# A change to a kernel

A Trainium2 kernel in raw Bass. Each change is traced through the code before it is run; then its result is given, and at the end why.

## The inputs

From the reference program:

~~~python
D_MODEL = 1024
BATCH = 1
SEQ = 256
DEPTH = 2
D_MIX = D_MODEL
GROUP_W = D_MIX // 4
MLA_HEADS = 4
MLA_NOPE = 64
MLA_ROPE = 32
MLA_V = GROUP_W // MLA_HEADS
MLA_Q_LORA = 192
MLA_KV_LORA = 128
ML_HEADS = 4
ML_DH = GROUP_W // ML_HEADS
ML_CHUNK = 64
SC_CH = GROUP_W
SC_WIDTH = 3
DF_HEADS = 4
DF_V = GROUP_W // DF_HEADS
DF_DK = DF_V // 2
Q_BLOCK = 128
ROPE_THETA = 10000.0
N_EXPERTS = 16
N_GROUPS = 4
E_PER_GROUP = N_EXPERTS // N_GROUPS
TOPK_GROUPS = 1
TOP_K = 2
D_EXPERT = 256
DN_ALPHA = (2 * DEPTH) ** 0.25
DN_BETA = (8 * DEPTH) ** -0.25
LN_EPS = 1e-5
RMS_EPS = 1e-6
IN_SIZES = (
    MLA_Q_LORA, MLA_KV_LORA, MLA_ROPE,
    GROUP_W, GROUP_W, GROUP_W, ML_HEADS, ML_HEADS, GROUP_W,
    SC_CH, SC_CH, SC_CH,
    2 * DF_HEADS * DF_DK, 2 * DF_HEADS * DF_DK, DF_HEADS * DF_V,
)
IN_COLS = sum(IN_SIZES)
kernel_name = "hybrid_mla_mlstm_conv_diffattn_grouped_moe"
_drawn_inputs = setup_inputs
def setup_inputs(seed: int = 0) -> dict:
    key = jax.random.key(seed)
    ks = iter(jax.random.split(key, 32))
    f32 = jnp.float32
    L = DEPTH
    def nrm(shape, scale):
        return jax.random.normal(next(ks), shape, f32) * scale
    def gain(shape):
        return 1.0 + nrm(shape, 0.02)
    return {
        "x": nrm((BATCH, SEQ, D_MODEL), 1.0),
        "c": nrm((BATCH, D_MODEL), 1.0),
        "w_ada": nrm((L, D_MODEL, 6 * D_MODEL), 0.5 * D_MODEL ** -0.5),
        "b_ada": nrm((L, 6 * D_MODEL), 0.02),
        "w_in": nrm((L, D_MODEL, IN_COLS), D_MODEL ** -0.5),
        "mla_g_q": gain((L, MLA_Q_LORA)),
        "mla_g_kv": gain((L, MLA_KV_LORA)),
        "mla_w_uq": nrm((L, MLA_Q_LORA, MLA_HEADS * (MLA_NOPE + MLA_ROPE)), MLA_Q_LORA ** -0.5),
        "mla_w_ukv": nrm((L, MLA_KV_LORA, MLA_HEADS * (MLA_NOPE + MLA_V)), MLA_KV_LORA ** -0.5),
        "ml_b_i": nrm((L, ML_HEADS), 0.1),
        "ml_b_f": jnp.linspace(3.0, 6.0, ML_HEADS, dtype=f32)[None, :] + nrm((L, ML_HEADS), 0.1),
        "sc_w": nrm((L, SC_WIDTH, SC_CH), SC_WIDTH ** -0.5),
        "df_lq1": nrm((L, DF_DK), 0.1),
        "df_lk1": nrm((L, DF_DK), 0.1),
        "df_lq2": nrm((L, DF_DK), 0.1),
        "df_lk2": nrm((L, DF_DK), 0.1),
        "df_g": gain((L, DF_V)),
        "w_out": nrm((L, D_MIX, D_MODEL), DN_BETA * D_MIX ** -0.5),
        "ln1_g": gain((L, D_MODEL)),
        "ln1_b": nrm((L, D_MODEL), 0.02),
        "w_router": nrm((D_MODEL, N_EXPERTS), D_MODEL ** -0.5),
        "b_router": nrm((N_EXPERTS,), 0.01),
        "w1": nrm((L, N_EXPERTS, D_MODEL, D_EXPERT), D_MODEL ** -0.5),
        "w3": nrm((L, N_EXPERTS, D_MODEL, D_EXPERT), D_MODEL ** -0.5),
        "w2": nrm((L, N_EXPERTS, D_EXPERT, D_MODEL), DN_BETA * D_EXPERT ** -0.5),
        "ln2_g": gain((L, D_MODEL)),
        "ln2_b": nrm((L, D_MODEL), 0.02),
    }
def setup_inputs(seed=0):
    import zlib
    import numpy as np
    out = dict(_drawn_inputs(seed))
    spreads = {}
    factors = {'mla_g_q': 8.0,
     'mla_g_kv': 8.0,
     'mla_w_uq': 2.813,
     'ml_b_i': 3.382,
     'df_lq1': 5.457,
     'df_lk1': 4.554,
     'df_lq2': 8.0,
     'df_lk2': 6.02,
     'df_g': 8.0}
    for name, (base, spread) in spreads.items():
        noise = np.random.default_rng([zlib.crc32(name.encode()), seed]).standard_normal(out[name].shape)
        drawn = base * np.exp(spread * noise) if base else spread * noise
        out[name] = __import__('jax').numpy.asarray(drawn.astype(out[name].dtype))
    for name, factor in factors.items():
        out[name] = (out[name] * factor).astype(out[name].dtype)
    return out
~~~

## The kernel

This version passes the check below. Parts that the changes do not touch are left out, as marked.

~~~python
import math
from contextlib import ExitStack
import concourse.bass as bass
import numpy as np
from concourse import mybir
F32 = mybir.dt.float32
BF16 = mybir.dt.bfloat16
I32 = mybir.dt.int32
ENG = mybir.EngineType
ALU = mybir.AluOpType
ACT = mybir.ActivationFunctionType
AX = mybir.AxisListType
P = 128
D = 1024
S = 256
NT = S // P
KC = D // P
DEPTH = 2
Q_LORA, KV_LORA, ROPE, NOPE = 192, 128, 32, 64
QK = NOPE + ROPE
NH = 4
DV = 64
DK = 32
GW = 256
N_EXP, N_GRP = 16, 4
F_EXP = 256
ALPHA = (2 * DEPTH) ** 0.25
LN_EPS = 1e-5
RMS_EPS = 1e-6
NEG = -1e30
W_IN_TILES = [(0, 256, "a"), (256, 96, "a2"), (2152, 256, "dq"), (2408, 256, "dk"), (2664, 256, "dv"),
              (1120, 264, "gates_o"), (864, 256, "mv"), (352, 256, "mq"), (608, 256, "mk"),
              (1384, 256, "cb"), (1640, 256, "cc"), (1896, 256, "ch")]
NW_IN = len(W_IN_TILES)
W_WIDTH = 264
W_SLOTS = 4
W_OUT_TILES = 4
W_TILES = NW_IN + W_OUT_TILES
E_SLOTS = 6
ADA_W = 1024
ADA_SLOTS = 3
ADA_COLS = 6 * D
ADA_TILES = KC * ADA_COLS // ADA_W
# ... lines 44 to 49 stand in the diff
C_GQ, C_GKV, C_DFG, C_L, C_BI, C_BF, C_SC = 0, 192, 320, 384, 512, 513, 514
N_CUR = 520
K_COS, K_SIN, K_PRIO, K_LI = 0, 2 * ROPE, 4 * ROPE, 4 * ROPE + N_EXP
# ... lines 53 to 76 left out
def build(nc, a, out):
    ctx = ExitStack()
    with ctx:
        def sb(name, shape, dt=F32):
            return ctx.enter_context(nc.sbuf_tensor(name, shape, dt))
        def sem(name):
            return ctx.enter_context(nc.semaphore(name))
        bank = [ctx.enter_context(nc.psum_tensor(f"bank{i}", [P, 512], F32)) for i in range(8)]
# ... lines 85 to 88 left out
        x_sb = sb("x_sb", [P, NT, D])
        uT = sb("uT", [P, KC, S])
        ln_gb = sb("ln_gb", [P, 2, D])
        gate_row = sb("gate_row", [P, 2, D])
# ... lines 93 to 100 left out
        w_rt = sb("w_rt", [P, KC, N_EXP])
        b_rt = sb("b_rt", [P, N_EXP])
        c_col = sb("c_col", [P, KC])
        mcol = sb("mcol", [P, 2, 2, KC])
        st = sb("st", [P, NT, 2, 6])
        mv = sb("mv", [P, NT, 2])
        var = sb("var", [P, 8])
        rstd = sb("rstd", [P, 8])
        neg_half = sb("neg_half", [P, 8])
# ... lines 110 to 131 left out
        tmp = sb("tmp", [P, 2 * D])
# ... lines 133 to 144 left out
        score = sb("score", [P, NT, N_EXP])
        gates = sb("gates", [P, NT, N_EXP])
        rt = sb("rt", [P, 320])
        group_bf = sb("group_bf", [P, NT, N_GRP], BF16)
        before_bf = sb("before_bf", [P, P], BF16)
        ones_bf = sb("ones_bf", [P, P], BF16)
        path = sb("path", [1, 1], I32)
        ident = ident_mask[:, 0:P]
# ... lines 153 to 159 left out
        xn = tmp[:, :].rearrange("p (t n) -> p t n", t=NT)
# ... lines 161 to 170 left out
        uTs, yg, silu, sgate, hT, gmove = [arena[:, moe_at[q]:moe_at[q + 1]] for q in range(len(MOE_WORDS))]
        uTs = uTs.rearrange("p (k s) -> p k s", k=KC)
        yg = yg.rearrange("p (g n) -> p g n", g=N_GRP)
        silu, sgate, hT, gmove = [b.rearrange("p (s n) -> p s n", s=2) for b in (silu, sgate, hT, gmove)]
        to_slot = uT[:, 0:4, :].rearrange("p k s -> p (k s)").rearrange("p (t n) -> p t n", t=NT)
        from_slot = uT[:, 4:8, :].rearrange("p k s -> p (k s)").rearrange("p (t n) -> p t n", t=NT)
        def pair_rows(ap, n):
            return ap.unsqueeze(2).to_broadcast([P, ap.shape[1], n])
# ... lines 179 to 188 left out
        w_in_sem = [sem(f"w_loaded{i}") for i in range(W_SLOTS)]
        w_free = sem("w_free")
        e_in_sem = [sem(f"e_loaded{i}") for i in range(E_SLOTS)]
        up_free = sem("up_free")
        down_free = sem("down_free")
        ada_in_sem = [sem(f"ada_loaded{i}") for i in range(ADA_SLOTS)]
# ... lines 195 to 200 stand in the diff
        out_done = sem("out_done")
        layer_sems = []
        def lsem(name):
            s = sem(name)
            layer_sems.append(s)
            return s
# ... lines 207 to 209 left out
        mod_cols, mcol_ready = lsem("mod_cols"), lsem("mcol_ready")
        var_ready, rstd_ready, xn_ready = lsem("var_ready"), lsem("rstd_ready"), lsem("xn_ready")
        xt_done, ut_act, ut_dve = lsem("xt_done"), lsem("ut_act"), lsem("ut_dve")
# ... lines 213 to 225 left out
        y_ready, y_t, y_out_act, y_out_dve, conv_ready = (lsem("y_ready"), lsem("y_t"), lsem("y_out_act"),
                                                          lsem("y_out_dve"), lsem("conv_ready"))
        mix_done, ln1_used = lsem("mix_done"), lsem("ln1_used")
        logits, score_ready = lsem("logits"), lsem("score_ready")
# ... lines 230 to 239 stand in the diff
        last_layer_sem = max(s.num for s in layer_sems)
# ... lines 241 to 247 left out
        def _(sp):
# ... lines 249 to 286 left out
            with sp.Fori(0, DEPTH) as l:
# ... lines 288 to 298 left out
                with sp.Fori(1, N_EXP // 2 - 1) as i:
                    for j in range(2):
                        with sp.If(l < DEPTH - 1):
                            load_next_ada(l, i + 1, j)
# ... lines 303 to 309 stand in the diff
            nc.gpsimd.memset(mod_acc[:, 2 * D:], 0.0).then_inc(acc_zero, 1)
            nc.gpsimd.memset(ones_bf[:], 1.0).then_inc(setup, 1)
            nc.gpsimd.memset(ones[:], 1.0).then_inc(setup, 1)
            nc.gpsimd.memset(zeros_bf[:], 0.0).then_inc(setup, 1)
            nc.gpsimd.memset(ones_s[:], 1.0)
# ... lines 315 to 334 stand in the diff
                nc.gpsimd.sem_clear(range(first_layer_sem, last_layer_sem + 1))
                nc.gpsimd.sem_inc(layer_go, 1)
        @block.scalar
        def _(act):
# ... lines 339 to 341 left out
            nc.scalar.activation(c_col[:], c_col[:], ACT.Silu).then_inc(c_ready, 1)
# ... lines 343 to 355 stand in the diff
                def row_param(c0, name, n):
                    param(cur[:, c0:c0 + n], a[name][bass.ds(l, 1), :].to_broadcast([P, n]))
# ... lines 358 to 370 left out
# ... lines 371 to 377 stand in the diff
                    "dq": lambda t: (zD[:, t, 0:256], DK ** -0.5), "dk": lambda t: (zD[:, t, 256:512], 1.0),
                    "dv": lambda t: (zD[:, t, 512:768], 1.0), "mv": lambda t: (m_v[:, t, :], 1.0),
# ... lines 380 to 437 left out
                for m in range(NMAP):
# ... lines 439 to 448 left out
                    else:
# ... lines 450 to 456 left out
                        nc.scalar.activation(decay[:, h % 2, P:384], src[:, P:384], ACT.Exp,
                                             bias=nr_em[:, 0, 1, h:h + 1]).then_inc(decay_ready, 1)
# ... lines 459 to 462 left out
                for n, (b, c0) in enumerate(((4, 0), (5, 6), (6, 2))):
# ... lines 464 to 481 stand in the diff
                    def silu_out(g, j):
                        act.wait_ge(h_done, 4 * g + j + 1)
                        act.wait_ge(h_ready, 4 * g + j + 1)
                        nc.scalar.activation(silu[:, j % 2, :], bank[j % 2][:, 0:S], ACT.Silu).then_inc(silu_done, 1)
# ... lines 486 to 500 left out
                with act.If(crowded > 0):
                    with act.Fori(0, N_EXP // 2) as i:
                        for s in range(4):
                            act.wait_ge(h_done, 4 * i + s + 1)
# ... lines 505 to 513 stand in the diff
            V = nc.vector
            chain = [0]
            def link(ins):
                chain[0] += 1
                ins.then_inc(v, 1)
                dve.wait_ge(v, chain[0])
            def ada_step(slot, slot_round, k_col, m):
                dve.wait_ge(ada_in_sem[slot], 16 * slot_round)
                part = mod_acc[:, m * ADA_W:(m + 1) * ADA_W]
                V.scalar_tensor_tensor(out=part, in0=ada_ring[slot][:], scalar=k_col, in1=part,
                                       op0=ALU.mult, op1=ALU.add).then_inc(ada_free, 1)
            dve.wait_ge(ident_in, 16)
# ... lines 526 to 549 stand in the diff
                V.tensor_copy(mcol[:, cols, 0, :], bank[b][:, 0:KC])
                V.tensor_scalar(mcol[:, cols, 1, :], bank[b][:, KC:2 * KC], 1.0, None, ALU.add).then_inc(mcol_ready, 1)
                dve.wait_ge(mcol_ready, cols + 1)
            def rotate(src, dst, heads, dst_heads=None):
# ... lines 554 to 562 left out
                link(V.tensor_tensor(r2[:, :, :, h:ROPE], src[:, :, :, 0:h], table(K_SIN, h, ROPE), ALU.mult))
                if dst_heads:
# ... lines 565 to 595 stand in the diff
# ... lines 596 to 599 left out
# ... lines 600 to 606 stand in the diff
                            dve.wait_ge(acc_bias_rest, 16)
                            nc.vector.sem_inc(tick, 1)
# ... lines 609 to 616 left out
                for t in range(NT):
                    for q, (c0, n) in enumerate(((0, Q_LORA), (Q_LORA, KV_LORA))):
                        z = zA[:, t, c0:c0 + n]
# ... lines 620 to 631 stand in the diff
                        ins = V.scalar_tensor_tensor(out=z, in0=z, scalar=rstd[:, 2 * t + q:2 * t + q + 1],
                                                     in1=cur[:, g:g + n], op0=ALU.mult, op1=ALU.mult)
                ins.then_inc(lat_ready, 1)
                for q in range(2):
                    c0 = C_L + 2 * q * DK
# ... lines 637 to 712 left out
                def diff_y():
# ... lines 714 to 725 left out
                    for t in range(NT):
                        om = o[t].rearrange("p (h two) d -> p h two d", two=2)
                        link(V.tensor_tensor(od[:, t * NH:(t + 1) * NH, :], om[:, :, 0, :], om[:, :, 1, :], ALU.add))
                    sq = tmp[:, 1536:2048].rearrange("p (g d) -> p g d", g=NT * NH)
# ... lines 730 to 736 stand in the diff
# ... lines 737 to 784 left out
                with dve.If(l < DEPTH - 1):
                    dve.wait_ge(acc_bias, 16 * (l + 2))
                    nc.vector.sem_inc(tick, 1)
# ... lines 788 to 801 stand in the diff
                pair = rt[:, 32:80].rearrange("p (g e) -> p g e", e=6)
                gs, gm, ge = rt[:, 80:88], rt[:, 88:90], rt[:, 90:98]
                gst, get = gs.rearrange("p (t g) -> p t g", t=NT), ge.rearrange("p (t g) -> p t g", t=NT)
                ms = rt[:, 98:130]
                one = [rt[:, 130:162], rt[:, 162:194]]
# ... lines 807 to 811 left out
                def te(ap):
                    return ap.rearrange("p (t e) -> p t e", t=NT)
# ... lines 814 to 823 left out
                link(V.tensor_tensor(get, get, pair_rows(gm, N_GRP), ALU.is_equal))
# ... lines 825 to 849 stand in the diff
                with dve.If(crowded < 1):
                    for t in range(NT):
                        for g in range(N_GRP):
                            ins = V.tensor_scalar(to_slot[:, t, g * CAP:(g + 1) * CAP], const[:, K_IOTA:K_IOTA + CAP],
# ... lines 854 to 859 stand in the diff
                                                  to_slot[:, t, g * CAP:(g + 1) * CAP] if isinstance(g, int) else
# ... lines 861 to 875 left out
                    def group_out(g):
                        dve.wait_ge(yg_done, g + 2)
                        V.tensor_copy(yg[:, g, 512:1024], bank[5][:, :]).then_inc(yg_dve, 1)
# ... lines 879 to 888 stand in the diff
                    with dve.Fori(0, N_GRP - 1) as g:
# ... lines 890 to 898 left out
                    for j in range(4):
                        hidden(N_GRP - 1, j)
                        if j < 2:
# ... lines 902 to 907 stand in the diff
# ... lines 908 to 923 left out
# ... lines 924 to 930 stand in the diff
            nc.tensor.sem_inc(w_free, W_SLOTS)
            nc.tensor.sem_inc(up_free, 2)
            nc.tensor.sem_inc(down_free, 2)
# ... lines 934 to 937 left out
            def then_free(mm):
                if owed:
                    mm.then_inc(owed.pop(), 1)
                return mm
            def mod_col(b, section, j):
                for k in range(KC):
# ... lines 944 to 959 stand in the diff
                w = w_ring[n % W_SLOTS]
                dst = bank[4 + step % 4]
                if half == 0:
                    pe.wait_ge(w_in_sem[n % W_SLOTS], 16 * (l * (W_TILES // W_SLOTS) + n // W_SLOTS + 1))
                if step >= 4:
                    pe.wait_ge(z_out, step - 3)
                for k in range(KC):
# ... lines 967 to 973 stand in the diff
                        mm = pe.matmul(dst[:, 0:width], uT[:, k, half * P:(half + 1) * P], w[:, k, 0:width],
# ... lines 975 to 1114 left out
            def turn_y(n):
# ... lines 1116 to 1119 left out
                for c in range(2):
                    for t in range(NT):
# ... lines 1122 to 1154 stand in the diff
                    for q in range(2):
                        pe.wait_ge(e_in_sem[3 * j + q], 16 * (l * (N_EXP // 2) + i + 1))
# ... lines 1157 to 1168 left out
            def expert_down(l, i, s):
# ... lines 1170 to 1179 left out
                            mm.then_inc(up_free, 1)
# ... lines 1181 to 1198 stand in the diff
                    for t in range(NT):
# ... lines 1200 to 1202 left out
            def group_up(l, g, j, first=False):
# ... lines 1204 to 1206 left out
                for q in range(2):
                    w = e_ring[3 * (j % 2) + q][:].rearrange("p (k f) -> p k f", k=KC)
# ... lines 1209 to 1215 stand in the diff
                            if q == 0 and c == 0 and k == 0 and not first:
# ... lines 1217 to 1231 left out
            def group_down(l, g, j, last=False):
# ... lines 1233 to 1245 left out
                mm.then_inc(yg_done if last else down_free, 1)
# ... lines 1247 to 1265 stand in the diff
                for n in range(NW_IN):
# ... lines 1267 to 1280 left out
                for m in range(NMAP + 3):
# ... lines 1282 to 1285 left out
                    if m >= 3:
# ... lines 1287 to 1296 stand in the diff
                last = N_EXP // 2 - 1
# ... lines 1298 to 1351 left out
~~~

## The check

Each version is built for the chip and then run in the instruction-level simulator with its race detector on. The run must end, and the outputs must be finite and agree with the reference within bounds. A version can fail by a data race, a semaphore race, a deadlock, NaN or inf, wrong values, a read of memory that it has not written, or a refusal by the build. The simulator fills memory that was never written with NaN and refuses most reads of bytes that still belong to an earlier tile. The race detector takes semaphore waits and drains, with what follows from them, as order. Queue order serves between TensorE's matmuls and transposes, except in the row-tile case below; on another engine it does not order a compute instruction's write after an earlier compute instruction's read, whatever the distance. It also counts as data races, when nothing orders them, two engines on one PSUM bank and 32-partition quadrant, reads included; two matmuls from different row tiles of one tiling mode into one bank and quadrant; and two Pool instructions in which different Q7 cores both read or both write the same 16 partitions, the cores being counted from each operand's start partition. A wait on an engine's compute instruction covers its earlier compute instructions. Most reads of SBUF or PSUM bytes last written under another tensor's name are refused, padding included.

## Change 1, to the kernel above

~~~diff
--- before.py
+++ after.py
@@ -44,6 +44,7 @@
 ADA_FIRST = KC * 2 * D // ADA_W
 ADA_BETWEEN = {n: range(3 * (n - 1), min(3 * n, ADA_TILES - ADA_FIRST)) for n in range(1, NW_IN)}
 ADA_AHEAD = 4
+COUNTS = 64
 CAP = P
 MOE_WORDS = (N_GRP * KC * CAP, N_GRP * D, 2 * S, 2 * S, 2 * S, 2 * S)
 N_ARENA = 11080
@@ -195,6 +196,8 @@
         ada_free = sem("ada_free")
         small_in = sem("small_in")
         ln_in = sem("ln_in")
+        entry_var, entry_rstd, entry_ready = sem("entry_var"), sem("entry_rstd"), sem("entry_ready")
+        entry_chain = sem("entry_chain")
         layer_fin = sem("layer_fin")
         layer_go = sem("layer_go")
         tick = sem("tick")
@@ -230,10 +233,10 @@
         diag_ready, g_ready, h_done, silu_done, h_ready, y_step, sg_done = (
             lsem("diag_ready"), lsem("g_ready"), lsem("h_done"), lsem("silu_done"), lsem("h_ready"),
             lsem("y_step"), lsem("sg_done"))
-        moe_done = lsem("moe_done")
+        moe_done, x_done = lsem("moe_done"), lsem("x_done")
         group_ready, ranks, path_ready, to_slot_ready = (lsem("group_ready"), lsem("ranks"), lsem("path_ready"),
                                                          lsem("to_slot_ready"))
-        sorted_done, us_act, us_dve = lsem("sorted_done"), lsem("us_act"), lsem("us_dve")
+        sorted_done, us_act = lsem("sorted_done"), lsem("us_act")
         turned_back, from_act, from_dve = lsem("turned_back"), lsem("from_act"), lsem("from_dve")
         yg_done, yg_act, yg_dve = lsem("yg_done"), lsem("yg_act"), lsem("yg_dve")
         first_layer_sem = min(s.num for s in layer_sems)
@@ -303,7 +306,7 @@
                         load_expert(l, i, j)
                 for j in range(2):
                     load_expert(l, N_EXP // 2 - 1, j)
-            sp.wait_ge(out_done, 16)
+            sp.wait_ge(out_done, 16 * NT)
         @block.gpsimd
         def _(pool):
             nc.gpsimd.memset(mod_acc[:, 0:2 * D], 0.0).then_inc(acc_zero, 1)
@@ -315,20 +318,28 @@
             nc.gpsimd.memset(neg_half[:], -0.5).then_inc(setup, 1)
             nc.gpsimd.sem_inc(layer_go, 1)
             pool.wait_ge(setup, 4)
-            def root(n, width):
+            def root(n, cols):
                 pool.wait_ge(var_ready, n)
-                nc.gpsimd.tensor_tensor(rstd[:, 0:width], var[:, 0:width], neg_half[:, 0:width],
-                                        ALU.pow).then_inc(rstd_ready, 1)
+                nc.gpsimd.tensor_tensor(rstd[:, cols], var[:, cols], neg_half[:, cols], ALU.pow).then_inc(rstd_ready, 1)
+            def entry_root(n, t):
+                pool.wait_ge(entry_var, n)
+                nc.gpsimd.tensor_tensor(rstd[:, t:t + 1], var[:, t:t + 1], neg_half[:, t:t + 1],
+                                        ALU.pow).then_inc(entry_rstd, 1)
+            for t in range(NT):
+                entry_root(t + 1, t)
             with pool.Fori(0, DEPTH) as l:
-                root(1, 2)
-                root(2, 4)
-                root(3, 8)
+                root(1, slice(0, 4))
                 with pool.If(l < DEPTH - 1):
                     pool.wait_ge(cols2, 1)
                     nc.gpsimd.memset(mod_acc[:], 0.0).then_inc(acc_zero, 1)
-                root(4, 2)
-                root(5, 2)
-                root(6, 2)
+                root(2, slice(0, 8))
+                for t in range(NT):
+                    root(3 + 2 * t, slice(t, t + 1))
+                    root(4 + 2 * t, slice(t, t + 1))
+                for t in range(NT):
+                    root(7 + t, slice(t, t + 1))
+                    with pool.If(l < DEPTH - 1):
+                        entry_root(NT * (l + 1) + (t + 1), t)
                 pool.drain().then_inc(layer_fin, 1)
                 pool.wait_ge(layer_fin, 4 * (l + 1))
                 nc.gpsimd.sem_inc(tick, 1)
@@ -343,13 +354,14 @@
             act.wait_ge(acc_zero, 2)
             act.dma_start(mod_acc[0:1, 2 * D:], a["b_ada"][0:1, 2 * D:]).then_inc(acc_bias_rest, 16)
             def evict_x(first_bank, cols):
-                for k in range(KC // 2):
-                    act.wait_ge(xt_done, xt_base[0] + 2 * (k // 2) + 2)
-                    act.wait_ge(mcol_ready, cols + 1)
-                    src = bank[first_bank + k // 2][:, (k % 2) * S:(k % 2 + 1) * S]
-                    nc.scalar.activation(uT[:, k, :], src, ACT.Identity, bias=mcol[:, cols, 0, k:k + 1],
-                                         scale=mcol[:, cols, 1, k:k + 1]).then_inc(ut_act, 1)
-            xt_base = [0]
+                for t in range(NT):
+                    for k in range(KC if t == 0 else KC // 2):
+                        act.wait_ge(xt_done, (cols * NT + t) * KC + 4 * (k // 4) + 4)
+                        act.wait_ge(mcol_ready, cols + 1)
+                        c0 = (k % 4) * P
+                        nc.scalar.activation(uT[:, k, t * P:(t + 1) * P], bank[first_bank + 2 * t + k // 4][:, c0:c0 + P],
+                                             ACT.Identity, bias=mcol[:, cols, 0, k:k + 1],
+                                             scale=mcol[:, cols, 1, k:k + 1]).then_inc(ut_act, 1)
             with act.Fori(0, DEPTH) as l:
                 def param(dst, src):
                     act.dma_start(dst, src).then_inc(small_in, 16)
@@ -371,7 +383,6 @@
                 param(ukv[:], a["mla_w_ukv"][l])
                 def ln_load(row, name):
                     act.dma_start(ln_gb[:, row, :], a[name][bass.ds(l, 1), :].to_broadcast([P, D])).then_inc(ln_in, 16)
-                xt_base[0] = 0
                 evict_x(0, 0)
                 dest = {
                     "a": lambda t: (zA[:, t, 0:256], 1.0), "a2": lambda t: (zA[:, t, 256:352], 1.0),
@@ -464,18 +475,17 @@
                     act.wait_ge(y_t, n + 1)
                     nc.scalar.activation(uT[:, c0:c0 + 2, :], bank[b][:, :].rearrange("p (c s) -> p c s", c=2),
                                          ACT.Copy).then_inc(y_out_act, 1)
-                xt_base[0] = KC
                 evict_x(4, 1)
                 act.wait_ge(ln1_used, 1)
                 ln_load(0, "ln2_g")
                 ln_load(1, "ln2_b")
-                act.wait_ge(logits, 1)
-                nc.scalar.activation(score[:], bank[7][:, 0:NT * N_EXP].rearrange("p (t e) -> p t e", t=NT),
+                act.wait_ge(logits, NT)
+                nc.scalar.activation(score[:], bank[0][:, 0:NT * N_EXP].rearrange("p (t e) -> p t e", t=NT),
                                      ACT.Sigmoid).then_inc(score_ready, 1)
                 act.wait_ge(path_ready, 1)
                 crowded = nc.values_load(path[0:1, 0:1], engines=[ENG.Activation], min_val=0, max_val=1)
                 with act.If(crowded < 1):
-                    for k in range(0, KC, 2):
+                    for k in range(KC):
                         act.wait_ge(sorted_done, k + 1)
                         nc.scalar.activation(uTs[:, k, :], bank[k][:, :], ACT.Identity, bias=mcol[:, 1, 0, k:k + 1],
                                              scale=mcol[:, 1, 1, k:k + 1]).then_inc(us_act, 1)
@@ -505,9 +515,12 @@
                             act.wait_ge(h_ready, 4 * i + s + 1)
                             nc.scalar.activation(silu[:, s % 2, :], bank[4 + s % 2][:, 0:S],
                                                  ACT.Silu).then_inc(silu_done, 1)
+                with act.If(l > DEPTH - 2):
+                    for t in range(NT):
+                        act.wait_ge(x_done, t + 1)
+                        act.dma_start(out[0, t * P:(t + 1) * P, :], x_sb[:, t, :]).then_inc(out_done, 16)
                 end_of_layer(act, l)
-            act.dma_start(out.rearrange("b (t p) d -> (b p) t d", p=P), x_sb[:]).then_inc(out_done, 16)
-            act.wait_ge(out_done, 16)
+            act.wait_ge(out_done, 16 * NT)
         @block.vector
         def _(dve):
             nc.vector.sem_inc(ada_free, ADA_SLOTS)
@@ -526,24 +539,27 @@
             V.tensor_copy(im_bf[:], ident_mask[:]).then_inc(im_ready, 1)
             V.tensor_scalar(before_bf[:], ident_mask[:, P:], 0.0, None, ALU.is_lt).then_inc(im_ready, 1)
             dve.wait_ge(x_in, 16)
-            def layer_stats(nth):
-                for t in range(NT):
-                    for half in range(2):
-                        V.bn_stats(st[:, t, half, :], x_sb[:, t, half * 512:(half + 1) * 512]).then_inc(v, 1)
-                        chain[0] += 1
+            def statistics(t, half):
+                V.bn_stats(st[:, t, half, :], x_sb[:, t, half * 512:(half + 1) * 512]).then_inc(v, 1)
+                chain[0] += 1
+            def variance(t, signal):
                 dve.wait_ge(v, chain[0])
-                for t in range(NT):
-                    V.bn_aggr(mv[:, t, :], st[:, t, :, :].rearrange("p a b -> p (a b)")).then_inc(v, 1)
-                    chain[0] += 1
-                dve.wait_ge(v, chain[0])
-                V.tensor_scalar(var[:, 0:NT], mv[:, :, 1], LN_EPS, None, ALU.add).then_inc(var_ready, 1)
-                dve.wait_ge(rstd_ready, nth)
+                link(V.bn_aggr(mv[:, t, :], st[:, t, :, :].rearrange("p a b -> p (a b)")))
+                V.tensor_scalar(var[:, t:t + 1], mv[:, t, 1:2], LN_EPS, None, ALU.add).then_inc(signal, 1)
             def normalise(t):
                 return V.tensor_scalar(xn[:, t, :], x_sb[:, t, :], mv[:, t, 0:1], rstd[:, t:t + 1], ALU.subtract, ALU.mult)
-            def evict_x(first_bank, cols, base):
+            def layer_norm(t, var_signal, root_signal, nth, ready):
+                for half in range(2):
+                    statistics(t, half)
+                variance(t, var_signal)
+                dve.wait_ge(root_signal, nth)
+                normalise(t).then_inc(ready, 1)
+            def evict_x(first_bank, cols):
+                t = 1
                 for k in range(KC // 2, KC):
-                    dve.wait_ge(xt_done, base + 2 * (k // 2) + 2)
-                    V.tensor_scalar(uT[:, k, :], bank[first_bank + k // 2][:, (k % 2) * S:(k % 2 + 1) * S],
+                    dve.wait_ge(xt_done, (cols * NT + t + 1) * KC)
+                    c0 = (k % 4) * P
+                    V.tensor_scalar(uT[:, k, t * P:(t + 1) * P], bank[first_bank + 2 * t + k // 4][:, c0:c0 + P],
                                     mcol[:, cols, 1, k:k + 1], mcol[:, cols, 0, k:k + 1], ALU.mult,
                                     ALU.add).then_inc(ut_dve, 1)
             def mod_columns(cols, b):
@@ -565,31 +581,33 @@
                     r1 = r1.to_broadcast([P, NT, dst_heads, ROPE])
                     r2 = r2.to_broadcast([P, NT, dst_heads, ROPE])
                 return V.tensor_tensor(dst, r1, r2, ALU.add)
-            def residual(gate, banks_done, nth, ln_wait, l):
+            def post_norm(t, gate, half_done, nth, ln_wait):
                 for half in range(2):
-                    for t in range(NT):
-                        banks_done(t, half)
-                        part = slice(half * 512, (half + 1) * 512)
-                        w = tmp[:, (2 * half + t) * 512:(2 * half + t + 1) * 512]
-                        link(V.tensor_tensor(w, bank[2 * t + half][:, :], gate_row[:, gate, part], ALU.mult))
-                        link(V.scalar_tensor_tensor(out=x_sb[:, t, part], in0=x_sb[:, t, part], scalar=ALPHA, in1=w,
-                                                    op0=ALU.mult, op1=ALU.add))
-                layer_stats(nth)
-                for t in range(NT):
-                    link(normalise(t))
+                    half_done(t, half)
+                    part = slice(half * 512, (half + 1) * 512)
+                    link(V.tensor_tensor(xn[:, t, part], bank[2 * t + half][:, :], gate_row[:, gate, part], ALU.mult))
+                    link(V.scalar_tensor_tensor(out=x_sb[:, t, part], in0=x_sb[:, t, part], scalar=ALPHA,
+                                                in1=xn[:, t, part], op0=ALU.mult, op1=ALU.add))
+                    statistics(t, half)
+                variance(t, var_ready)
                 ln_wait()
-                for t in range(NT):
-                    link(V.tensor_tensor(x_sb[:, t, :], xn[:, t, :], ln_gb[:, 0, :], ALU.mult))
-                for t in range(NT):
-                    last = V.tensor_tensor(x_sb[:, t, :], x_sb[:, t, :], ln_gb[:, 1, :], ALU.add)
-                    if t == NT - 1:
-                        return last
-                    link(last)
+                link(V.scalar_tensor_tensor(out=xn[:, t, :], in0=x_sb[:, t, :], scalar=mv[:, t, 0:1], in1=ln_gb[:, 0, :],
+                                            op0=ALU.subtract, op1=ALU.mult))
+                dve.wait_ge(rstd_ready, nth)
+                return V.scalar_tensor_tensor(out=x_sb[:, t, :], in0=xn[:, t, :], scalar=rstd[:, t:t + 1],
+                                              in1=ln_gb[:, 1, :], op0=ALU.mult, op1=ALU.add)
+            for t in range(NT):
+                for half in range(2):
+                    V.bn_stats(st[:, t, half, :], x_sb[:, t, half * 512:(half + 1) * 512]).then_inc(entry_chain, 1)
+                dve.wait_ge(entry_chain, 3 * t + 2)
+                V.bn_aggr(mv[:, t, :], st[:, t, :, :].rearrange("p a b -> p (a b)")).then_inc(entry_chain, 1)
+                dve.wait_ge(entry_chain, 3 * t + 3)
+                V.tensor_scalar(var[:, t:t + 1], mv[:, t, 1:2], LN_EPS, None, ALU.add).then_inc(entry_var, 1)
+            for t in range(NT):
+                dve.wait_ge(entry_rstd, t + 1)
+                normalise(t).then_inc(entry_ready, 1)
             with dve.Fori(0, DEPTH) as l:
                 chain[0] = 0
-                layer_stats(1)
-                for t in range(NT):
-                    normalise(t).then_inc(xn_ready, 1)
                 with dve.If(l < 1):
                     dve.wait_ge(c_ready, 1)
                     dve.wait_ge(acc_bias, 16)
@@ -600,7 +618,7 @@
                 dve.drain().then_inc(acc_first, 1)
                 dve.wait_ge(mod_cols, 1)
                 mod_columns(0, 7)
-                evict_x(0, 0, 0)
+                evict_x(0, 0)
                 def ada_rest(lo, hi):
                     with dve.If(l < 1):
                         if lo == 0:
@@ -620,12 +638,12 @@
                         ins = V.tensor_tensor_reduce(out=t1[:, (2 * t + q) * 192:(2 * t + q) * 192 + n], in0=z, in1=z, scale=1.0 / n, scalar=RMS_EPS, op0=ALU.mult,
                                                      op1=ALU.add, accum_out=var[:, 2 * t + q:2 * t + q + 1])
                 ins.then_inc(var_ready, 1)
-                dve.wait_ge(var_ready, 2)
+                dve.wait_ge(var_ready, 1)
                 dve.wait_ge(const_in, 16 * 4)
                 rotate(zA[:, :, 320:352].unsqueeze(2), kf[:, :, :].rearrange("p t (h c) -> p t h c", h=NH)[:, :, :, NOPE:QK],
                        1, NH).then_inc(v, 1)
                 chain[0] += 1
-                dve.wait_ge(rstd_ready, 2)
+                dve.wait_ge(rstd_ready, 1)
                 for t in range(NT):
                     for q, (c0, n, g) in enumerate(((0, Q_LORA, C_GQ), (Q_LORA, KV_LORA, C_GKV))):
                         z = zA[:, t, c0:c0 + n]
@@ -730,7 +748,7 @@
                     link(V.tensor_tensor(sq, od, od, ALU.mult))
                     link(V.tensor_reduce(rt[:, 0:8], sq, AX.X, ALU.add))
                     V.tensor_scalar(var[:, 0:8], rt[:, 0:8], 1.0 / DV, RMS_EPS, ALU.mult, ALU.add).then_inc(var_ready, 1)
-                    dve.wait_ge(rstd_ready, 3)
+                    dve.wait_ge(rstd_ready, 2)
                     link(V.tensor_tensor(od, od, pair_rows(rstd[:, 0:8], DV), ALU.mult))
                     V.tensor_tensor(yN[:, :, 512:768].rearrange("p t (h d) -> p t h d", h=NH),
                                     od.rearrange("p (t h) d -> p t h d", t=NT),
@@ -788,14 +806,13 @@
                     for b in range(ADA_AHEAD):
                         next_ada(b // 2, b % 2)
                 def mix_wait(t, half):
-                    dve.wait_ge(mix_done, 4 * half + 3 + t)
-                residual(0, mix_wait, 4, lambda: dve.wait_ge(ln_in, 64 * l + 32), l).then_inc(ln1_used, 1)
-                dve.wait_ge(ln1_used, 1)
-                layer_stats(5)
-                for t in range(NT):
-                    normalise(t).then_inc(xn_ready, 1)
-                evict_x(4, 1, KC)
-                dve.wait_ge(ut_dve, KC)
+                    dve.wait_ge(mix_done, 4 * t + 2 * half + 2)
+                for t in range(NT):
+                    link(post_norm(t, 0, mix_wait, 3 + 2 * t, lambda: dve.wait_ge(ln_in, 64 * l + 32)))
+                    layer_norm(t, var_ready, rstd_ready, 4 + 2 * t, xn_ready)
+                    if t == NT - 1:
+                        nc.vector.sem_inc(ln1_used, 1)
+                evict_x(4, 1)
                 sel = rt[:, 0:32]
                 selt = sel.rearrange("p (t e) -> p t e", t=NT)
                 selg = sel.rearrange("p (g e) -> p g e", e=4)
@@ -825,25 +842,26 @@
                 V.tensor_copy(group_bf[:], get).then_inc(group_ready, 1)
                 link(V.tensor_copy(grp, ge))
                 link(V.tensor_scalar(ge, ge, -NEG, NEG, ALU.mult, ALU.add))
-                link(V.tensor_tensor(ms.rearrange("p (g e) -> p g e", e=4), selg, pair_rows(ge, 4), ALU.add))
-                for r in range(2):
-                    link(V.tensor_reduce(mx, te(ms), AX.X, ALU.max))
-                    link(V.tensor_tensor(te(one[r]), te(ms), pair_rows(mx, N_EXP), ALU.is_equal))
-                    link(V.tensor_tensor(te(one[r]), te(one[r]), prio_e, ALU.mult))
-                    link(V.tensor_reduce(q1, te(one[r]), AX.X, ALU.max))
-                    link(V.tensor_tensor(te(one[r]), te(one[r]), pair_rows(q1, N_EXP), ALU.is_equal))
-                    if r == 0:
-                        link(V.scalar_tensor_tensor(out=ms, in0=one[0], scalar=NEG, in1=ms, op0=ALU.mult, op1=ALU.add))
-                link(V.tensor_tensor(one[0], one[0], one[1], ALU.add))
-                link(V.tensor_tensor(te(ws), score[:], te(one[0]), ALU.mult))
-                link(V.tensor_reduce(wsum, te(ws), AX.X, ALU.add))
-                link(V.reciprocal(wsum, wsum))
-                link(V.tensor_tensor(gates[:], te(ws), pair_rows(wsum, N_EXP), ALU.mult))
                 dve.wait_ge(ranks, 1)
-                link(V.tensor_reduce(most, bank[6][:, 8:12], AX.X, ALU.max))
+                link(V.tensor_reduce(most, bank[0][:, COUNTS + 8:COUNTS + 12], AX.X, ALU.max))
+                link(V.tensor_tensor(earlier, bank[0][:, COUNTS:COUNTS + 8], grp, ALU.mult))
                 V.tensor_scalar(path[0:1, 0:1], most[0:1, :], float(CAP), None, ALU.is_gt).then_inc(path_ready, 1)
-                link(V.tensor_tensor(earlier, bank[6][:, 0:8], grp, ALU.mult))
                 link(V.tensor_reduce(rank, earlier.rearrange("p (t g) -> p t g", t=NT), AX.X, ALU.add))
+                def choose_experts():
+                    link(V.tensor_tensor(ms.rearrange("p (g e) -> p g e", e=4), selg, pair_rows(ge, 4), ALU.add))
+                    for r in range(2):
+                        link(V.tensor_reduce(mx, te(ms), AX.X, ALU.max))
+                        link(V.tensor_tensor(te(one[r]), te(ms), pair_rows(mx, N_EXP), ALU.is_equal))
+                        link(V.tensor_tensor(te(one[r]), te(one[r]), prio_e, ALU.mult))
+                        link(V.tensor_reduce(q1, te(one[r]), AX.X, ALU.max))
+                        link(V.tensor_tensor(te(one[r]), te(one[r]), pair_rows(q1, N_EXP), ALU.is_equal))
+                        if r == 0:
+                            link(V.scalar_tensor_tensor(out=ms, in0=one[0], scalar=NEG, in1=ms, op0=ALU.mult, op1=ALU.add))
+                    link(V.tensor_tensor(one[0], one[0], one[1], ALU.add))
+                    link(V.tensor_tensor(te(ws), score[:], te(one[0]), ALU.mult))
+                    link(V.tensor_reduce(wsum, te(ws), AX.X, ALU.add))
+                    link(V.reciprocal(wsum, wsum))
+                    link(V.tensor_tensor(gates[:], te(ws), pair_rows(wsum, N_EXP), ALU.mult))
                 nc.vector.sem_inc(h_ready, 2)
                 dve.wait_ge(path_ready, 1)
                 crowded = nc.values_load(path[0:1, 0:1], engines=[ENG.DVE], min_val=0, max_val=1)
@@ -854,6 +872,7 @@
                                                   rank[:, t:t + 1], grp[:, t * N_GRP + g:t * N_GRP + g + 1],
                                                   ALU.is_equal, ALU.mult)
                     ins.then_inc(to_slot_ready, 1)
+                    choose_experts()
                     def gate_move(g, j):
                         for t in range(NT):
                             ins = V.tensor_scalar(gmove[:, j % 2, t * CAP:(t + 1) * CAP],
@@ -879,10 +898,6 @@
                     dve.wait_ge(to_slot_ready, 1)
                     for j in range(2):
                         gate_move(0, j)
-                    for k in range(1, KC, 2):
-                        dve.wait_ge(sorted_done, k + 1)
-                        V.tensor_scalar(uTs[:, k, :], bank[k][:, :], mcol[:, 1, 1, k:k + 1], mcol[:, 1, 0, k:k + 1],
-                                        ALU.mult, ALU.add).then_inc(us_dve, 1)
                     nc.vector.sem_inc(yg_dve, 1)
                     dve.wait_ge(turned_back, 2)
                     V.tensor_copy(from_slot[:, 1, :], bank[7][:, :]).then_inc(from_dve, 1)
@@ -902,6 +917,7 @@
                             gate_move(N_GRP - 1, j + 2)
                     group_out(N_GRP - 1)
                 with dve.If(crowded > 0):
+                    choose_experts()
                     def expert(i, j):
                         for t in range(NT):
                             ins = V.tensor_scalar(gmove[:, j, t * P:(t + 1) * P], ident, gates[:, t, bass.ds(2 * i + j, 1)],
@@ -924,7 +940,12 @@
                     with dve.Fori(N_EXP // 2 - 2, N_EXP // 2) as i:
                         for j in range(2):
                             expert(i, j)
-                residual(1, lambda t, half: dve.wait_ge(moe_done, 2 * half + t + 1), 6, lambda: dve.wait_ge(ln_in, 64 * l + 64), l).then_inc(v, 1)
+                for t in range(NT):
+                    post_norm(t, 1, lambda t, half: dve.wait_ge(moe_done, 2 * t + half + 1), 7 + t,
+                              lambda: dve.wait_ge(ln_in, 64 * l + 64)).then_inc(x_done, 1)
+                    with dve.If(l < DEPTH - 1):
+                        dve.wait_ge(x_done, t + 1)
+                        layer_norm(t, entry_var, entry_rstd, NT * (l + 1) + (t + 1), entry_ready)
                 end_of_layer(dve, l)
         @block.tensor
         def _(pe):
@@ -944,16 +965,11 @@
                     cols = mod_acc[:, section * D + k:section * D + k + KC * (P - 1) + 1:KC]
                     mm = pe.matmul(bank[b][:, j * KC + k:j * KC + k + 1], cols, ones[:, 0:1], start=True, stop=True)
                 return mm
-            def turn_x(first_bank, base):
-                for t in range(NT):
-                    pe.wait_ge(xn_ready, base + t + 1)
-                    for k in range(KC):
-                        if k == 1 and t == 0:
-                            then_free(mm)
-                        mm = pe.transpose(bank[first_bank + k // 2][:, (k % 2) * S + t * P:(k % 2) * S + (t + 1) * P],
-                                          xn[:, t, k:k + KC * (P - 1) + 1:KC], ident)
-                        if t == NT - 1:
-                            mm.then_inc(xt_done, 1)
+            def turn_x(first_bank, t):
+                for k in range(KC):
+                    c0 = (k % 4) * P
+                    pe.transpose(bank[first_bank + 2 * t + k // 4][:, c0:c0 + P], xn[:, t, k:k + KC * (P - 1) + 1:KC],
+                                 ident).then_inc(xt_done, 1)
             def w_step(l, n, half):
                 kind, width = W_IN_TILES[n][2], W_IN_TILES[n][1]
                 step = 2 * n + half
@@ -967,7 +983,10 @@
                     if k == 1:
                         then_free(mm)
                     if step == 0:
-                        pe.wait_ge(ut_act if k < KC // 2 else ut_dve, k % (KC // 2) + 1)
+                        pe.wait_ge(ut_act, k + 1)
+                    elif step == 1 and k == 0:
+                        pe.wait_ge(ut_act, KC + KC // 2)
+                        pe.wait_ge(ut_dve, KC // 2)
                     if kind in ("mq", "mk", "cb", "cc", "ch"):
                         mm = pe.matmul(dst[:, 0:S], w[:, k, half * P:(half + 1) * P], uT[:, k, :], start=(k == 0), stop=(k == KC - 1))
                     else:
@@ -1122,33 +1141,36 @@
                         mm = pe.transpose(bank[4 + n][:, c * S + t * P:c * S + (t + 1) * P],
                                           yN[:, t, c0 + c * P:c0 + (c + 1) * P], ident)
                 mm.then_inc(y_t, 1)
-            def w_out_step(l, s):
+            def w_out_step(l, t, s):
                 n = NW_IN + s
                 w = w_ring[n % W_SLOTS]
-                pe.wait_ge(w_in_sem[n % W_SLOTS], 16 * (l * (W_TILES // W_SLOTS) + n // W_SLOTS + 1))
-                if s == 0:
+                if t == 0:
+                    pe.wait_ge(w_in_sem[n % W_SLOTS], 16 * (l * (W_TILES // W_SLOTS) + n // W_SLOTS + 1))
+                if t == 0 and s == 0:
                     pe.wait_ge(conv_ready, 1)
                     pe.wait_ge(y_out_act, 3)
                     pe.wait_ge(p_act, 12)
                     pe.wait_ge(p_dve, NH)
-                for t in range(NT):
-                    dst = bank[2 * t + s // 2][:, (s % 2) * 256:(s % 2 + 1) * 256]
-                    for k in range(KC):
-                        if k == 1:
-                            then_free(mm)
-                        mm = pe.matmul(dst, uT[:, k, t * P:(t + 1) * P], w[:, k, 0:256], start=(k == 0), stop=(k == KC - 1))
-                    mm.then_inc(mix_done, 1)
-                owed.append(w_free)
-            def router():
-                for t in range(NT):
-                    for k in range(KC):
-                        if t == 0:
-                            pe.wait_ge(ut_act if k < KC // 2 else ut_dve, KC // 2 + k % (KC // 2) + 1)
-                        if t == 0 and k == 0:
-                            pe.wait_ge(ut_dve, KC)
-                        mm = pe.matmul(bank[7][:, t * N_EXP:(t + 1) * N_EXP], uT[:, k, t * P:(t + 1) * P], w_rt[:, k, :],
-                                       start=(k == 0), stop=(k == KC - 1))
-                mm.then_inc(logits, 1)
+                for k in range(KC):
+                    mm = pe.matmul(bank[2 * t + s // 2][:, (s % 2) * 256:(s % 2 + 1) * 256], uT[:, k, t * P:(t + 1) * P],
+                                   w[:, k, 0:256], start=(k == 0), stop=(k == KC - 1))
+                    if k == 0:
+                        then_free(mm)
+                mm.then_inc(mix_done, 1)
+                if t == NT - 1:
+                    owed.append(w_free)
+            def router(t):
+                for k in range(KC):
+                    if t == 0:
+                        pe.wait_ge(ut_act, KC + KC // 2 + k + 1)
+                    elif k == 0:
+                        pe.wait_ge(ut_act, 2 * (KC + KC // 2))
+                        pe.wait_ge(ut_dve, KC)
+                    mm = pe.matmul(bank[0][:, t * N_EXP:(t + 1) * N_EXP], uT[:, k, t * P:(t + 1) * P], w_rt[:, k, :],
+                                   start=(k == 0), stop=(k == KC - 1))
+                    if k == 0:
+                        then_free(mm)
+                return mm
             def expert_up(l, i, s):
                 j, c = s // 2, s % 2
                 if c == 0:
@@ -1181,18 +1203,18 @@
                 if c == 1:
                     mm.then_inc(down_free, 1)
             def bracket(start):
-                for b in (0, 2, 1, 3):
+                for b in range(4):
                     mm = pe.matmul(bank[b][:, :], zeros_bf[:, 0:P], zeros_bf[:], start=start, stop=not start,
                                    skip_group_check=True)
                     if not start:
                         mm.then_inc(moe_done, 1)
             def count_tokens():
                 pe.wait_ge(group_ready, 1)
-                pe.matmul(bank[6][:, 0:4], before_bf[:], group_bf[:, 0, :], start=True, stop=True)
-                pe.matmul(bank[6][:, 4:8], before_bf[:], group_bf[:, 1, :], start=True, stop=False)
-                pe.matmul(bank[6][:, 4:8], ones_bf[:], group_bf[:, 0, :], start=False, stop=True)
-                pe.matmul(bank[6][:, 8:12], ones_bf[:], group_bf[:, 0, :], start=True, stop=False)
-                pe.matmul(bank[6][:, 8:12], ones_bf[:], group_bf[:, 1, :], start=False, stop=True).then_inc(ranks, 1)
+                pe.matmul(bank[0][:, COUNTS + 0:COUNTS + 4], before_bf[:], group_bf[:, 0, :], start=True, stop=True)
+                pe.matmul(bank[0][:, COUNTS + 4:COUNTS + 8], before_bf[:], group_bf[:, 1, :], start=True, stop=False)
+                pe.matmul(bank[0][:, COUNTS + 4:COUNTS + 8], ones_bf[:], group_bf[:, 0, :], start=False, stop=True)
+                pe.matmul(bank[0][:, COUNTS + 8:COUNTS + 12], ones_bf[:], group_bf[:, 0, :], start=True, stop=False)
+                pe.matmul(bank[0][:, COUNTS + 8:COUNTS + 12], ones_bf[:], group_bf[:, 1, :], start=False, stop=True).then_inc(ranks, 1)
             def sort_tokens():
                 pe.wait_ge(to_slot_ready, 1)
                 for k in range(KC):
@@ -1209,7 +1231,7 @@
                     for c in range(2):
                         for k in range(KC):
                             if first and q == 0 and c == 0:
-                                pe.wait_ge((us_act, us_dve)[k % 2], k // 2 + 1)
+                                pe.wait_ge(us_act, k + 1)
                             moving = uTs[:, k, g * CAP:(g + 1) * CAP] if isinstance(g, int) else uTs[:, k, bass.ds(g * CAP, CAP)]
                             mm = pe.matmul(bank[j % 2][:, (2 * q + c) * CAP:(2 * q + c + 1) * CAP],
                                            w[:, k, c * P:(c + 1) * P], moving, start=(k == 0), stop=(k == KC - 1))
@@ -1247,19 +1269,24 @@
             def scatter():
                 pe.wait_ge(from_act, 1)
                 pe.wait_ge(from_dve, 1)
-                order = [(0, 0), (1, 0), (0, 1), (1, 1)]
-                for g in range(N_GRP):
-                    pe.wait_ge(yg_act, g + 2)
-                    pe.wait_ge(yg_dve, g + 2)
-                    for t, half in order:
-                        mm = pe.matmul(bank[2 * t + half][:, :], from_slot[:, t, g * CAP:(g + 1) * CAP],
-                                       yg[:, g, half * 512:(half + 1) * 512], start=(g == 0), stop=(g == N_GRP - 1))
-                        if g == N_GRP - 1:
-                            mm.then_inc(moe_done, 1)
-                        elif g == 0 and (t, half) == order[0]:
-                            mm.then_inc(down_free, 1)
+                pe.wait_ge(yg_act, N_GRP)
+                pe.wait_ge(yg_dve, N_GRP)
+                def put(t, half, g):
+                    return pe.matmul(bank[2 * t + half][:, :], from_slot[:, t, g * CAP:(g + 1) * CAP],
+                                     yg[:, g, half * 512:(half + 1) * 512], start=(g == 0), stop=(g == N_GRP - 1))
+                for t in range(NT):
+                    for half in range(2):
+                        for g in range(N_GRP - 1):
+                            mm = put(t, half, g)
+                            if t == 0 and half == 0 and g == 0:
+                                mm.then_inc(down_free, 1)
+                        if t == 0:
+                            pe.wait_ge((yg_act, yg_dve)[half], N_GRP + 1)
+                        put(t, half, N_GRP - 1).then_inc(moe_done, 1)
             with pe.Fori(0, DEPTH) as l:
-                turn_x(0, 0)
+                for t in range(NT):
+                    pe.wait_ge(entry_ready, NT * l + (t + 1))
+                    turn_x(0, t)
                 pe.wait_ge(acc_first, 1)
                 mod_col(7, 0, 0)
                 mod_col(7, 1, 1).then_inc(mod_cols, 1)
@@ -1287,10 +1314,13 @@
                         values(m - 3)
                 for n in range(3):
                     turn_y(n)
-                for s in range(W_OUT_TILES):
-                    w_out_step(l, s)
-                turn_x(4, NT)
-                router()
+                for t in range(NT):
+                    for s in range(W_OUT_TILES):
+                        w_out_step(l, t, s)
+                for t in range(NT):
+                    pe.wait_ge(xn_ready, t + 1)
+                    turn_x(4, t)
+                    router(t).then_inc(logits, 1)
                 count_tokens()
                 pe.wait_ge(path_ready, 1)
                 crowded = nc.values_load(path[0:1, 0:1], engines=[ENG.PE], min_val=0, max_val=1)
~~~

### Trace

1. Hunks in order.
   - `COUNTS = 64`: a column offset in bank 0.
   - New semaphores `entry_var`, `entry_rstd`, `entry_ready`, `entry_chain`. `x_done` joins the layer semaphores; `us_dve` goes.
   - SP waits `out_done` 32.
   - Pool: entry roots, then roots 1 to 8 on column slices; the `mod_acc` memset now stands between roots 1 and 2.
   - ACT: `evict_x` goes per token tile; scores come from bank 0; ACT evicts all eight sorted banks; output DMAs go per tile under `If(l > DEPTH - 2)`.
   - DVE helpers: `statistics`, `variance`, `layer_norm`, `post_norm` replace `layer_stats` and `residual`; the entry norm precedes the loop.
   - DVE layer: renumbered waits; counts read before the expert choice; `choose_experts` called in both `crowded` branches; the tail alternates `post_norm` with a conditional `layer_norm`.
   - PE: `turn_x` per tile, `w_out_step` per (t, s), `router(t)`, counts in bank 0, `bracket` and `scatter` reordered.

2. Do the transposes and evictions agree? `turn_x` adds 8 to `xt_done` per tile. ACT waits `(cols * NT + t) * KC + 4 * (k // 4) + 4`: 4, 8, 12 for cols 0, and 20, 24, 28 for cols 1. DVE waits 16 and 32. Each value means the four transposes into the bank being read are finished. For t=1, ACT reads bank `first_bank + 2` and DVE reads `first_bank + 3`. No bank is shared.

3. `ut_act` rises by 8 + 4 = 12 per eviction and `ut_dve` by 4. Step 0 waits k+1; step 1 waits 12 and 4. `router(0)` waits 13 to 20, `router(1)` waits 24 and 8. These are exactly the available totals.

4. Is bank 0 free for the router? DVE reads bank 0 in `post_norm(0)` under `link`, then `xn_ready` rises, and PE waits for that before `turn_x(4, 0)`. `count_tokens` waits `group_ready`, which follows the score read. `path_ready` comes after the linked reads of `most` and `earlier`, so neither `bracket` nor `sort_tokens` overtakes them. Each `start=True` falls after the previous group in that bank is complete.

5. Roots. `var_ready` runs 1 (latent), 2 (`diff_y`), 3 and 4 (t=0), 5 and 6 (t=1), then 7 and 8. Pool serves the same sequence and DVE waits `rstd_ready` at the same values. The moved memset waits `cols2`, whose increment is in left-out lines, so whether it precedes `diff_y` is not shown.

6. Weight release. `owed` is appended only for t=1; the frees go on the k=0 matmul of the next step, the last one in `router(0)`. Four releases remain. `ln1_used` is a sequencer increment, but the last `ln_gb` read was linked, hence complete. Closed.

7. Sorted banks. ACT waits `sorted_done` k+1 and raises `us_act` eight times; the first up group waits all eight before it reaches bank 1. In `scatter`, `yg_act` and `yg_dve` 4 cover groups 0 to 2, and 5 covers the last; `moe_done` 1 to 4 follows (t, half), and so does `bracket`. DVE waits `2 * t + half + 1`. These match.

8. How does `link` count under a branch? It is
   `chain[0] += 1; ins.then_inc(v, 1); dve.wait_ge(v, chain[0])`.
   `chain[0]` is a Python number advanced when the code is emitted; `v` rises only when the instruction runs. An instruction in a branch not taken advances one and not the other. `chain[0] = 0` at the layer start goes with `v` starting each layer at zero.

9. `choose_experts` holds 1 + (5 + 1) + 5 + 5 = 17 links. It is emitted under `dve.If(crowded < 1)` and again under `dve.If(crowded > 0)`. Let the counter be c before them, and equal to `v`. Uncrowded: the first call brings `v` to c+17 and the counter to c+17. The second is emitted but skipped: the counter is c+34, `v` stays c+17. The first link of `post_norm(0, 1, ...)` then waits for c+35 at least, while `v` reaches c+18. Crowded: the first call is skipped, and the very first link of the second waits c+18 with `v` at c+1. Could an unseen line restore the counter? Lines 861 to 875, 890 to 898 and 908 to 923 are not printed, so this place alone is not entirely closed.

10. The tail is printed in full:
    `with dve.If(l < DEPTH - 1): dve.wait_ge(x_done, t + 1); layer_norm(t, entry_var, ...)`.
    `layer_norm` advances the counter by two in `statistics` and by one in `variance`'s `link`. On l=0 the branch runs and both sides rise by 3. On l=1 it is skipped. Let the counter be d after `post_norm(0, ...)`, with `v` = d. For t=1 the emitted code counts from d+3: its first link waits `v` ≥ d+4, yet the multiply brings `v` to d+1 only. Nothing else printed raises `v` during that wait. No line between the two trips resets `chain[0]`.

11. What follows from that stop? DVE never raises `x_done` to 2. ACT, in its output loop for l=1, waits `x_done` 2, so the second output DMA is not issued, and SP's `out_done` 32 is never met. All engines sit waiting. This holds without regard to `crowded`.

12. Remaining places. The entry norm keeps its own `entry_chain`: waits 2, 3, 5, 6 match its increments. Pool's entry roots wait `NT * (l + 1) + (t + 1)`, 3 and 4 for l=0, and DVE raises them to the same numbers. `xn[:, t]` for the next layer is read by PE after `entry_ready` 3 and 4. In `post_norm` the rewrites of `xn`, `mv` and `rstd` each come behind a wait that covers the earlier reads. The possible overlap of `rank` with `choose_experts` scratch lies in left-out lines.

13. Weighing: bank, root and eviction counts close on printed lines. The fault is the emitted count of `v` running ahead of the semaphore across branches not taken. It is expected in layer 0 after the expert branches, and at the latest in layer 1's second `post_norm`. No data race was found ahead of it. The forecast is a hang on a `v` wait of the vector engine.

Verdict before the run: it deadlocks (chance of passing: 4 in 100).

### Result

The version deadlocked.

~~~text
DeadlockException: Deadlock detected!
simulate(): machine quiescent with 13 timeline(s) still parked — deadlock:
  Core 0: DVE waits for an instruction of its own.
  The program has branches, so an instruction said to be still to come may never run.
  Core 0: DVE is stuck at I-2407 (TensorScalarPtr, kernel.py:589): vector_chain (Sem137) is 90 and must be >= 107. DVE I-1238 (TensorTensor, kernel.py:579) adds 1 on each pass of its loop, and DVE is stuck in that loop at I-2407; 127 more instructions would add to it.
  Core 0: ACT is stuck at I-1099 (RegisterAlu): layer_go (Sem134) is 1 and must be >= 2. PL I-635 (ISA, kernel.py:346) would add 1, but comes 13 instructions after I-601, where
~~~

## Trying a fix

Step 9 found it: `vector_chain` at 90 against 107 on DVE is c+18 against c+35, 17 links emitted again by the second `choose_experts`. ACT's `layer_go` 1 against 2 is its end-of-layer wait. Step 10's skipped `layer_norm` needs the same cure, three increments per token tile.

~~~diff
--- before.py
+++ after.py
@@ -848,5 +848,7 @@
                 V.tensor_scalar(path[0:1, 0:1], most[0:1, :], float(CAP), None, ALU.is_gt).then_inc(path_ready, 1)
                 link(V.tensor_reduce(rank, earlier.rearrange("p (t g) -> p t g", t=NT), AX.X, ALU.add))
+                before_choice = chain[0]
                 def choose_experts():
+                    chain[0] = before_choice
                     link(V.tensor_tensor(ms.rearrange("p (g e) -> p g e", e=4), selg, pair_rows(ge, 4), ALU.add))
                     for r in range(2):
@@ -947,4 +949,6 @@
                         dve.wait_ge(x_done, t + 1)
                         layer_norm(t, entry_var, entry_rstd, NT * (l + 1) + (t + 1), entry_ready)
+                    with dve.If(l > DEPTH - 2):
+                        nc.vector.sem_inc(v, 3)
                 end_of_layer(dve, l)
         @block.tensor
~~~

Both copies of `choose_experts` now count from c to c+17, and exactly one of them runs. In the last layer `sem_inc(v, 3)` stands in for the skipped links; the preceding links have been waited for, so no earlier increment of `v` is pending. The risk is another `link` in a left-out branch line, or a fault in the last tail or output DMAs that the hang hid. Passing is likely. Chance of passing: 83 in 100.

The patched version passed the check.

The pass confirms that the two edits together close the hang: the run ended with right values, though not on a chip. It is a cure, since each wait on `v` again names a count its path reaches, and the edits add no wait. Neither edit was tested alone, and the run does not show that the crowded branch ran. Reading `layer_go` as ACT's end-of-layer wait rests on the left-out `end_of_layer`; the reset assumes no other `link` in the left-out lines of the branches.

## Why change 1 failed

The rule comes from the code: a wait value fixed at emission must be reached on every path that meets the wait, and not before the increments that it stands for. Before the change the expert choice was emitted once, outside the branches, and `layer_stats` stood in straight-line code. The second fault obeys the same rule: the increments of a skipped branch must be supplied elsewhere, or the counter must not keep them. Where one of two branches always runs, both may count from the same value, if both add the same number. A chip would be harmed too, since the Trainium skill's page on debugging hangs names unsatisfiable semaphore waits as a cause.

The trace in hindsight. Steps 8 and 9 decided the first stop. Step 9 left open whether left-out lines restore the counter; the failing run settles that they do not. Step 10's fault is real by the code, but the failing run stopped before it, and the patched version mends it in the same try, so no run showed it alone. Step 5 left the place of the moved memset open; the pass shows no deadlock or race from it, but not where `cols2` rises.

To carry over. When a change puts helper calls that advance an emission-time counter inside runtime branches, compare the counter with the semaphore on each path, taken and skipped, at the first wait after the branch.
